# A change to a kernel

A Trainium2 kernel in Tile. Each change is traced through the code before it is run; then its result is given, and at the end why.

## The inputs

From the reference program:

~~~python
D_MODEL = 1024
BATCH = 1
SEQ = 512
DEPTH = 1
EPS = 1e-6
A_GROUPS = 8
A_GROUP_DIM = D_MODEL // A_GROUPS
A_WIDTH = A_GROUPS * A_GROUP_DIM
CHUNK = 128
B_HEADS = 8
B_HEAD_DIM = D_MODEL // 16
B_V_DIM = 2 * B_HEAD_DIM
QK_WIDTH = B_HEADS * 2 * B_HEAD_DIM
B_WIDTH = B_HEADS * B_V_DIM
Q_BLOCK = 128
IN_COLS = 2 * A_WIDTH + 2 * QK_WIDTH + B_WIDTH
N_GROUPS = 4
EXPERTS_PER_GROUP = 8
N_EXPERTS = N_GROUPS * EXPERTS_PER_GROUP
TOP_K = 2
D_EXPERT = D_MODEL // 4
MOE_BLOCK = 128
CHUNK_2 = 64
SB_BLOCK = 128
DN_HEADS = 4
DN_DK = 128
DN_DV = 128
DN_CONV = 4
SB_HEADS = 8
SB_DH = 64
DN_WIDTH = DN_HEADS * DN_DV
SB_WIDTH = SB_HEADS * SB_DH
N_BRANCH = 2
A_QKV1 = 2 * DN_HEADS * DN_DK + DN_WIDTH
A_Z1 = A_QKV1 + DN_WIDTH
A_B1 = A_Z1 + DN_HEADS
A_A1 = A_B1 + DN_HEADS
B_QKV1 = A_A1 + 3 * SB_WIDTH
B_Z1 = B_QKV1 + SB_WIDTH
G1 = B_Z1 + N_BRANCH * D_MODEL
PROJ_WIDTH = G1
_drawn_inputs = setup_inputs
def setup_inputs(seed=0):
    out = dict(first_inputs(seed))
    for name, value in second_inputs(seed + 1).items():
        if name != "x":
            out[name + "_2"] = value
    return out
def setup_inputs(seed=0):
    import zlib
    import numpy as np
    out = dict(_drawn_inputs(seed))
    spreads = {}
    factors = {'v_norm_g': 3.841,
     'b_s': 3.051,
     'q_norm_g': 4.395,
     'k_norm_g': 2.943,
     'lambda_k1': 5.281,
     'lambda_q2': 5.657,
     'sub_norm_g': 4.047,
     'b_gate': 3.865,
     'b_rg': 6.009,
     'b_re': 4.889,
     'norm_gain_2': 5.877,
     'b_gate_2': 8.0,
     'dn_out_gain_2': 8.0,
     'sb_q_gain_2': 8.0,
     'sb_k_gain_2': 8.0}
    for name, (base, spread) in spreads.items():
        noise = np.random.default_rng([zlib.crc32(name.encode()), seed]).standard_normal(out[name].shape)
        drawn = base * np.exp(spread * noise) if base else spread * noise
        out[name] = __import__('jax').numpy.asarray(drawn.astype(out[name].dtype))
    for name, factor in factors.items():
        out[name] = (out[name] * factor).astype(out[name].dtype)
    return out
~~~

## The kernel

This version passes the check below. Parts that the changes do not touch are left out, as marked.

~~~python
import math
from contextlib import ExitStack, contextmanager, nullcontext
import concourse.bass as bass
import concourse.tile as tile
from concourse import mybir
from concourse._compat import with_exitstack
from concourse.masks import make_identity
F = mybir.dt.float32
R = mybir.dt.float32r
I32 = mybir.dt.int32
BF = mybir.dt.bfloat16
AF = mybir.ActivationFunctionType
OP = mybir.AluOpType
AX = mybir.AxisListType
PSUM = bass.MemoryType.PSUM
P = 128
# ... lines 17 to 23 left out
    K.tc.cur_priority = value
    yield
    K.tc.cur_priority = old
def rsqrt_newton(K, out, src, scale, n, tag):
    eng = K.nc.vector
# ... lines 29 to 31 left out
    eng.tensor_scalar(v, src, scale, EPS, op0=OP.mult, op1=OP.add)
    ti = t.bitcast(I32)
    eng.tensor_scalar(ti, v.bitcast(I32), 1, None, op0=OP.logical_shift_right)
    eng.tensor_scalar(y.bitcast(I32), ti, -1.0, float(0x5F3759DF), op0=OP.mult, op1=OP.add)
    for it in range(3):
        eng.scalar_tensor_tensor(t, y, -0.5, y, op0=OP.mult, op1=OP.mult)
        eng.tensor_mul(t, t, v)
        last = eng.scalar_tensor_tensor(out if it == 2 else y, t, 1.5, y, op0=OP.add, op1=OP.mult)
# ... lines 40 to 54 stand in the diff
    return parts
def dense(K, xs, W, n0, nk, evac, name, stationary="x", width=512, hook=None):
    nc = K.nc
    raws = load_w(K, W, n0, width, nk, name, hook)
    acc = [K.psd.tile([P, 512], F, name=f"acc_{name}_{t}", tag="acc") for t in range(4)]
    for k in range(0, nk, 2):
        wH = K.wp.tile([P, 2, width], R, name=f"wH_{name}_{k}", tag="wH", bufs=K.nwh)
        wL = K.wp.tile([P, 2, width], R, name=f"wL_{name}_{k}", tag="wL", bufs=K.nwh)
        split_plain(K, wH, wL, raws[k // 4][:, k % 4:k % 4 + 2], nc.gpsimd if k // 2 in K.pool_split else None)
        for kk in range(2):
            d = k + kk
            H, L = xs(d)
            for t in range(4):
                ts = slice(t * P, t * P + P)
                s, e = d == 0, d == nk - 1
                if stationary == "x":
                    nc.tensor.matmul(acc[t][:, :width], H[:, ts], wH[:, kk], start=s, stop=False)
                    nc.tensor.matmul(acc[t][:, :width], H[:, ts], wL[:, kk], start=False, stop=False)
# ... lines 73 to 79 left out
def transpose_x(K, x, rcol, gcol, hs, name):
    nc = K.nc
    src = [K.t8.tile([P, 4, 512], F, name=f"xn_{name}{n}", tag="t8") for n in range(2)]
# ... lines 83 to 85 left out
    for d in range(8):
        ps = K.psb.tile([P, 512], F, name=f"psT_{name}_{d}", tag="b", bufs=3)
        for t in range(4):
            nc.tensor.transpose(ps[:, t * P:t * P + P], src[d // 4][:, t, (d % 4) * P:(d % 4) * P + P], K.ident)
        H, L = hs(d)
        split_scaled(K, H, L, ps, gcol[:, d:d + 1])
def row_rms(K, src, out, name, both=False):
    nc = K.nc
    ss = K.sm.tile([P, 4, 2], F, name=f"ss_{name}", tag="ss")
    for t in range(4):
        for half in range(2):
            junk = K.sp.tile([P, 512], F, name=f"junk_{name}_{half}_{t}", tag=("junk", "jo")[half if both else 0],
                             bufs=(2, 1)[half if both else 0])
            if both and half:
                nc.vector.tensor_tensor_reduce(out=junk, in0=src[half][:, t], in1=src[half][:, t], op0=OP.mult, op1=OP.add,
                                               scale=1.0, scalar=0.0, accum_out=ss[:, t, half:half + 1])
# ... lines 102 to 116 left out
        K.c_off[key] = (cols, off)
        off += n
    ps = K.psb.tile([P, P], F, name=f"ps_cc{name}", tag="b", bufs=3)
    nc.tensor.transpose(ps, rows, K.ident)
    nc.vector.tensor_copy(cols, ps)
def consts_early(K, I):
    K.ident = K.cp.tile([P, P], F, name="ident")
    make_identity(K.nc, K.ident)
    K.c_off = {}
# ... lines 126 to 128 left out
    K.cc = colf
# ... lines 130 to 142 left out
def alibi(K):
    nc = K.nc
    base_i = K.sp.tile([P, 512], I32, name="base_i", tag="junk", bufs=2)
    nc.gpsimd.iota(base_i, [[1, 512]], base=-384, channel_multiplier=-1)
    base = K.cp.tile([P, 512], F, name="alibi")
# ... lines 148 to 151 left out
def neg_lambda(K, I):
    nc = K.nc
    lamv = K.sp.tile([P, 4, 64], F, name="lamv", tag="junk", bufs=2)
    for j, nm in enumerate(("lambda_q1", "lambda_k1", "lambda_q2", "lambda_k2")):
        nc.sync.dma_start(lamv[:, j], I[nm].to_broadcast((P, 64)))
    lp = K.sm.tile([P, 2, 64], F, name="lamp")
    nc.vector.tensor_mul(lp, lamv[:, 0::2], lamv[:, 1::2])
# ... lines 159 to 164 stand in the diff
def first_attention(K, I, hs, filler):
    nc = K.nc
    w_in = I["w_in"][0]
    base = K.alibi
    def load_half(hh):
        tok = {}
        ssq = {}
        for nm, n0 in (("q", 2048), ("k", 3072)):
            T = K.t8.tile([P, 4, 512], F, name=f"{nm}tok{hh}", tag="t8")
            ss = K.sm.tile([P, 4, 8], F, name=f"ss{nm}{hh}")
            def ev(t, acc, T=T, ss=ss, nm=nm):
                nc.scalar.copy(T[:, t], acc)
                junk = K.sp.tile([P, 512], F, name=f"jk{nm}{hh}{t}", tag="junk", bufs=2)
                nc.scalar.activation(junk, acc, AF.Square)
                nc.vector.tensor_reduce(ss[:, t], junk.rearrange("p (g d) -> p g d", d=64), axis=AX.X, op=OP.add)
            K.pool_split = (0, 1) if (nm, hh) == ("q", 0) else ()
            dense(K, hs, w_in, n0 + 512 * hh, 8, ev, f"{nm}{hh}")
# ... lines 182 to 190 left out
        V = K.t8.tile([P, 4, 512], F, name=f"vtok{hh}", tag="t8")
# ... lines 192 to 198 left out
    def scores(hh, j, Q, Kt):
        h = 4 * hh + j
        cs = slice(j * P, j * P + P)
        qk = K.t8r.tile([P, 4, 512], R, name=f"qkT{h}", tag="t8r")
        for i, (src, g) in enumerate(((Q, "gq"), (Kt, "gk"))):
# ... lines 204 to 213 left out
        for b in range(4):
# ... lines 215 to 217 left out
            for i, (u, w) in enumerate(((0, 2), (0, 3), (1, 2))):
                for c in range(2):
                    rs = slice(64 * c, 64 * c + 64)
# ... lines 221 to 235 left out
    def mix(st, V, O):
        h, cs, s, rec, coef, offs = st
        pso = K.psb.tile([P, 4, P], F, name=f"pso{h}", tag="ob", bufs=1)
        for b in range(4):
# ... lines 240 to 245 left out
            aT = K.sp.tile([P, 4, P], F, name=f"aT{h}_{b}", tag="aT", bufs=2)
# ... lines 247 to 253 left out
    def finish(hh, O):
        ss = K.sm.tile([P, 4, 4], F, name=f"sso{hh}")
        for t in range(4):
            junk = K.sp.tile([P, 512], F, name=f"jo{hh}{t}", tag="jo", bufs=1)
            nc.scalar.activation(junk, O[:, t], AF.Square)
            nc.vector.tensor_reduce(ss[:, t], junk.rearrange("p (g d) -> p g d", d=P), axis=AX.X, op=OP.add)
        r = K.sm.tile([P, 16], F, name=f"ro{hh}")
        rsqrt_newton(K, r, ss.rearrange("p a b -> p (a b)"), 1.0 / P, 16, f"o{hh}")
        for t in range(4):
            v = O[:, t].rearrange("p (g d) -> p g d", d=P)
            nc.vector.tensor_mul(v, v, r[:, 4 * t:4 * t + 4].unsqueeze(2).to_broadcast((P, 4, P)))
    def yb_half(hh, O):
        H = K.t8.tile([P, 4, 512], R, name=f"ybH{hh}", tag="t8")
        L = K.t8.tile([P, 4, 512], R, name=f"ybL{hh}", tag="t8")
# ... lines 268 to 275 left out
    for hh in range(2):
# ... lines 277 to 279 left out
        if True:
            O = K.t8.tile([P, 4, 512], F, name=f"otok{hh}", tag="t8")
# ... lines 282 to 289 left out
        K.tc.cur_priority = p0 + 20000
# ... lines 291 to 296 left out
        V = K.t8.tile([P, 4, 512], F, name=f"va{n}", tag="t8")
# ... lines 298 to 300 left out
            junk = K.sp.tile([P, 512], F, name=f"jva{n}{t}", tag="junk", bufs=2)
# ... lines 302 to 318 left out
        ps = K.psb.tile([P, 4, P], F, name=f"pswsT{q}", tag="b", bufs=3)
# ... lines 320 to 335 left out
        H = K.t8.tile([P, 4, 512], R, name=f"yaH{n}", tag="t8")
        L = K.t8.tile([P, 4, 512], R, name=f"yaL{n}", tag="t8")
# ... lines 338 to 364 left out
        H = K.t8.tile([P, 4, 512], R, name=f"mH_{bkey}{n}", tag="t8")
        L = K.t8.tile([P, 4, 512], R, name=f"mL_{bkey}{n}", tag="t8")
# ... lines 367 to 372 left out
def first_block(K, I, dbg):
# ... lines 374 to 377 left out
        t = K.t8.tile([P, 4, 512], F, name=f"x{half}", tag="t8")
# ... lines 379 to 382 left out
    K.alibi = alibi(K)
# ... lines 384 to 386 left out
    for half in range(2):
        h.append((K.t8.tile([P, 4, 512], R, name=f"hH{half}", tag="t8"),
                  K.t8.tile([P, 4, 512], R, name=f"hL{half}", tag="t8")))
# ... lines 390 to 404 left out
def out_and_logits(K, I, m, xr):
    nc = K.nc
    wr = K.cp.tile([P, 8, 36], F, name="wr")
    K.br = K.cp.tile([P, 36], F, name="br")
# ... lines 409 to 414 left out
    gg = K.t8r.tile([P, 2, 1024], F, name="g2b", tag="t8r")
    K.g2b = gg[:, 0]
    nc.scalar.dma_start(K.g2b, I["norm2_g"].to_broadcast((P, 1024)))
    G2 = K.t8r.tile([P, 2, 1024], F, name="G2", tag="t8r")
    K.Gs = [G2[:, 0], G2[:, 1], gg[:, 1]]
    for G in K.Gs:
        nc.gpsimd.memset(G, 0.0)
    K.h2d = K.dp.tile([512, 1024], F, name="x1d")
    K.ss2 = K.sm.tile([P, 4, 2], F, name="ss_n2")
    K.pre = {}
    def prefetch(e):
        K.pre[e] = moe_weights(K, I, e)
    x1, K.lgh = [], []
    for n in range(2):
        xo = K.t8.tile([P, 4, 512], F, name=f"x1_{n}", tag="t8")
# ... lines 430 to 447 left out
        for t in range(4):
            junk = K.sp.tile([P, 512], F, name=f"jn2{n}{t}", tag="jo", bufs=1)
            nc.scalar.activation(junk, xo[:, t], AF.Square, accum_out=K.ss2[:, t, n:n + 1])
# ... lines 451 to 457 left out
        psl = [K.psd.tile([P, 512], F, name=f"pslog{n}{t}", tag="acc") for t in range(4)]
        for d in range(4):
            for t in range(4):
                nc.tensor.matmul(psl[t][:, :36], xT[:, d, t * P:t * P + P], wr[:, 4 * n + d], start=(d == 0), stop=(d == 3))
        for t in range(4):
            if n:
                with K.tc.issue_after(rdone.ins):
                    nc.vector.tensor_add(lgh[:, t], K.lgh[:, t], psl[t][:, :36])
# ... lines 466 to 472 stand in the diff
    nc, V = K.nc, K.nc.vector
    it = K.sp.tile([P, 2, P], I32, name="it", tag="junk", bufs=2)
    nc.gpsimd.iota(it[:, 0], [[1, P]], base=0, channel_multiplier=0)
    nc.gpsimd.iota(it[:, 1, 0:1], [[0, 1]], base=0, channel_multiplier=1)
    nc.gpsimd.iota(it[:, 1, 1:9], [[1, 8]], base=-8, channel_multiplier=0)
    K.slot = K.cp.tile([P, P], F, name="slot")
    V.tensor_copy(K.slot, it[:, 0])
    K.pj = K.cp.tile([P, 9], F, name="pj")
    V.tensor_copy(K.pj, it[:, 1, 0:9])
    pf = K.pj[:, 0:1]
# ... lines 483 to 489 stand in the diff
    K.ustr = K.cp.tile([P, 2, P], BF, name="ustr")
    V.tensor_sub(K.ustr[:, 0], K.uinc, K.ident)
    V.tensor_copy(K.ustr[:, 1], K.ones)
    K.JJ = K.cp.tile([P, 64], F, name="JJ")
    V.tensor_add(K.JJ, K.ident[:, 0:64], K.ident[:, 64:128])
def router(K):
# ... lines 496 to 499 left out
    def tmp(*shape):
        nonlocal off
        n = 1
        for v in shape:
            n *= v
        a = scr[:, off:off + n]
        off += n
        if len(shape) == 2:
            a = a.rearrange("p (a b) -> p a b", b=shape[1])
        elif len(shape) == 3:
            a = a.rearrange("p (a b c) -> p a b c", b=shape[1], c=shape[2])
        return a
    V = nc.vector
    def bc(a, shape):
        return a.to_broadcast((P,) + shape)
# ... lines 515 to 520 left out
        V.tensor_reduce(mx, src, axis=AX.X, op=OP.max)
        V.tensor_tensor(oh, src, bc(mx.unsqueeze(3), (4, g, n)), op=OP.is_equal)
        V.tensor_mul(oh, oh, bc(jf[:, :n].unsqueeze(1).unsqueeze(1), (4, g, n)))
        V.tensor_reduce(fi, oh, axis=AX.X, op=OP.min)
        V.tensor_tensor(oh, oh, bc(fi.unsqueeze(3), (4, g, n)), op=OP.is_equal)
# ... lines 526 to 531 left out
    V.scalar_tensor_tensor(le2, oh1, NEG, le, op0=OP.mult, op1=OP.add)
# ... lines 533 to 535 left out
    E1, E2 = oh1, oh2
    V.tensor_mul(E1, E1, bc(og.unsqueeze(3), (4, 4, 8)))
    V.tensor_mul(E2, E2, bc(og.unsqueeze(3), (4, 4, 8)))
    M = K.sm.tile([P, 5, 32], BF, name="Mcount")
    Mv = M[:, 0:4].rearrange("p t e -> p (t e)")
    E1f, E2f = (a.rearrange("p t g e -> p (t g e)") for a in (E1, E2))
    V.tensor_add(Mv, E1f, E2f)
    pre = K.sm.tile([P, 5, 32], BF, name="precount")
    V.memset(pre[:, 0], 0.0)
    for t in range(4):
        V.tensor_add(pre[:, t + 1], pre[:, t], M[:, t])
    psp = K.psb.tile([P, 5, 32], F, name="pspos", tag="b", bufs=3)
    nc.tensor.matmul(psp[:, 0:4], K.ustr[:, 0], M[:, 0:4], start=True, stop=False)
    nc.tensor.matmul(psp[:, 0:4], K.ustr[:, 1], pre[:, 0:4], start=False, stop=True)
    nc.tensor.matmul(psp[:, 4], K.ustr[:, 1], pre[:, 4], start=True, stop=True)
    K.posm = K.cp.tile([P, 4, 32], F, name="posm")
# ... lines 552 to 581 stand in the diff
    K.mxi = K.cp.tile([P, 1], I32, name="mxi")
    V.tensor_copy(K.mxi, mxc)
    eg = tmp(4, 4)
    with K.tc.issue_after(done):
        V.tensor_sub(eg, lg[:, :, 0:4], bc(gm, (4, 4)))
    nc.scalar.activation(eg, eg, AF.Exp)
    gate = tmp(4)
    V.tensor_reduce(gate, eg, axis=AX.X, op=OP.add)
    V.reciprocal(gate, gate)
    d12, e2 = tmp(4, 4), tmp(4)
    with K.tc.issue_after(done):
        V.tensor_sub(d12, m2, m1)
    V.tensor_mul(d12, d12, og)
    V.tensor_reduce(e2, d12, axis=AX.X, op=OP.add)
    nc.scalar.activation(e2, e2, AF.Exp)
# ... lines 597 to 617 stand in the diff
        def src(w):
            return I[w][0][bass.ds(e, 1)].rearrange("o a b -> (o a) b")
        nm = "d"
    else:
        def src(w):
            return I[w][0][e]
        nm = str(e)
    w13 = []
    for q in range(2):
        t = K.t8.tile([P, 4, 512], F, name=f"w13_{nm}_{q}", tag="t8")
        for j, w in enumerate(("w1", "w3")):
            nc.sync.dma_start(t[:, :, 256 * j:256 * j + 256],
                              src(w)[512 * q:512 * q + 512, :].rearrange("(p c) n -> p c n", p=P))
        w13.append(t)
    if dyn or e % 3 == 2:
        w2 = K.wp.tile([P, 2, 1024], F, name=f"w2_{nm}", tag="raw", bufs=K.nraw)
    else:
        w2 = K.t8.tile([P, 2, 1024], F, name=f"w2_{nm}", tag="t8")
    nc.sync.dma_start(w2, src("w2").rearrange("(c p) n -> p c n", p=P))
    return w13, w2
def gather_rows(K, G, idx):
# ... lines 639 to 652 stand in the diff
        for d in range(4):
            nc.tensor.transpose(ps[:, d].rearrange("p a b -> p (a b)"), G[:, 512 * q + d:512 * q + 512:4], K.ident)
        H, L = S[:, 4 * q:4 * q + 4, :, 0], S[:, 4 * q:4 * q + 4, :, 1]
# ... lines 656 to 668 stand in the diff
                st = S[:, d, j].rearrange("p a b -> p (a b)")
                nc.tensor.matmul(a, st, wH[:, kk], start=(d == 0), stop=False)
                mm = nc.tensor.matmul(a, st, wL[:, kk], start=False, stop=(d == 7))
        K.last_in = mm
        if mid is not None and k == 2:
            with K.tc.issue_after(spl.ins), K.tc.issue_after(mm.ins):
                mid()
# ... lines 676 to 682 stand in the diff
        th = K.sp.tile([P, 2, 64], F, name=f"th{nm}{j}", tag="th", bufs=2)
        nc.scalar.activation(th, pm[:, 0:2], AF.Tanh, scale=0.5)
        hid = K.sp.tile([P, 2, 64], F, name=f"hid{nm}{j}", tag="hid", bufs=2)
        nc.vector.scalar_tensor_tensor(th, th, 1.0, pm[:, 0:2], op0=OP.add, op1=OP.mult)
        nc.vector.scalar_tensor_tensor(hid, th, 0.5, pm[:, 2:4], op0=OP.mult, op1=OP.mult)
        out.append(hid)
    return out
def expert_out(K, po, j, hid, w2):
    for n in range(2):
# ... lines 692 to 796 stand in the diff
    K.ones = c.tile([P, P], F, name="ones")
    nc.gpsimd.memset(K.ones, 1.0)
    K.uinc = c.tile([P, P], F, name="uinc")
    nc.gpsimd.affine_select(out=K.uinc, in_=K.ones, pattern=[[1, P]], base=0, channel_multiplier=-1,
                            compare_op=OP.is_ge, fill=0.0)
    up = K.sp.tile([P, P], F, name="upper", tag="junk", bufs=2)
    nc.vector.tensor_sub(up, K.uinc, K.ident)
    K.negm = c.tile([P, 2, P], BF, name="negm")
    nc.vector.tensor_copy(K.negm[:, 0], K.ident)
    nc.vector.tensor_scalar(K.negm[:, 1], up, -NEG, NEG, op0=OP.mult, op1=OP.add)
    xi = K.sp.tile([P, 2, P], I32, name="xi", tag="jo", bufs=1)
# ... lines 808 to 812 left out
    lm = [K.sp.tile([P, 4, P], F, name=f"lm{i}", tag="aT", bufs=2) for i in range(2)]
# ... lines 814 to 818 left out
    K.mask0 = c.tile([P, 2, P], F, name="mask0")
    K.maskl = c.tile([P, 4, P // 2], F, name="maskl")
    nc.vector.tensor_copy(K.mask0[:, 0], lm[0])
    for l0, n in ((0, 4), (4, 1)):
        ps = K.psb.tile([P, n, P], F, name=f"ps_lm{l0}", tag="b", bufs=3)
# ... lines 824 to 832 left out
    K.ntri = c.tile([P, 2, P], R, name="ntri")
# ... lines 834 to 839 left out
def delta_inputs(K, I, hs, W):
# ... lines 841 to 843 left out
    for ti, nm in enumerate(("k", "q", "v")):
# ... lines 845 to 847 left out
        T = K.t8.tile([P, 4, 512], F, name=f"tok2{nm}", tag="t8")
        def ev(h, acc, nm=nm, U=U, T=T, col0=col0, ti=ti):
# ... lines 850 to 855 left out
                nc.vector.scalar_tensor_tensor(y, U[:, h, j:j + 512], K.cc("cw", 12 * j + j0), y, op0=OP.mult, op1=OP.add)
            nc.scalar.activation(th, y, AF.Tanh, scale=0.5)
            nc.vector.scalar_tensor_tensor(y, th, 1.0, y, op0=OP.add, op1=OP.mult)
            ps = K.psb.tile([P, 4, P], F, name=f"psc{nm}{h}", tag="b", bufs=3)
            for t in range(4):
                nc.tensor.transpose(ps[:, t], y[:, t * P:t * P + P], K.ident)
            dst = T[:, :, h * P:h * P + P]
            if nm == "v":
                nc.scalar.activation(dst, ps, AF.Copy, scale=0.5)
            else:
                nc.scalar.copy(dst, ps)
                nc.scalar.activation(th.rearrange("p (t d) -> p t d", d=P), ps, AF.Square)
                nc.vector.tensor_reduce(ss[:, ti, :, h], th.rearrange("p (t d) -> p t d", d=P), axis=AX.X, op=OP.add)
        K.pool_split = (0, 1) if nm == "k" else (1, 3)
        dense(K, hs, W, col0, 8, ev, f"a{nm}", stationary="w")
        tok[nm] = T
    r = K.sm.tile([P, 2, 16], F, name="rqk")
    rsqrt_newton(K, r.rearrange("p a b -> p (a b)"), ss.rearrange("p a t h -> p (a t h)"), 0.25, 32, "qk2")
    nc.vector.tensor_scalar_mul(r[:, 0], r[:, 0], 0.5)
    nc.vector.tensor_scalar_mul(r[:, 1], r[:, 1], 0.5 * 128 ** -0.5)
# ... lines 876 to 888 stand in the diff
    nc.scalar.activation(l, a, AF.Abs)
    nc.scalar.activation(l, l, AF.Exp, scale=-1.0)
    nc.scalar.activation(l, l, AF.Ln, bias=1.0)
    g = K.sm.tile([P, 4, 4], F, name="gdel")
    nc.vector.scalar_tensor_tensor(g, a, 0.0, l, op0=OP.max, op1=OP.add)
    nc.vector.scalar_tensor_tensor(g, g, -1.0, al[:, 0:1].to_broadcast((P, 4, 4)), op0=OP.mult, op1=OP.mult)
    gf = g.rearrange("p t h -> p (t h)")
    ps = K.psb.tile([P, 2, 16], F, name="psgc", tag="b", bufs=3)
# ... lines 897 to 903 left out
    nc.scalar.activation(ex, ex, AF.Exp)
# ... lines 905 to 907 left out
def delta_prep(K, t, tok, r, dg, qT, kqT):
# ... lines 909 to 918 left out
    for src, dst in ((kn, kT), (qn, qT[:, t])):
        ps = K.psb.tile([P, 4, P], F, name=f"pskT{t}", tag="b", bufs=3)
# ... lines 921 to 933 left out
    nc.scalar.activation(DL, DL, AF.Exp, scale=-1.0)
# ... lines 935 to 946 left out
    MT, T, Tt, X = (W5[:, i] for i in range(4))
# ... lines 948 to 967 left out
    def out(st, nm, tag="b", bufs=3):
        ps = K.psb.tile([P, 4, P // 2], F, name=f"ps{nm}{st['t']}_{lb}", tag=tag, bufs=bufs)
        return ps.rearrange("p h (n b) -> p h n b", b=2 ** lb)
    vs = []
    for st in sts:
        MT, T, Tt, X = (st["W5"][:, i] for i in (0, 1, 2, 3 + lb % 2))
# ... lines 974 to 981 left out
    for st, Te, To, Xe, X, Tt in vs:
# ... lines 983 to 986 left out
    for st, Te, To, Xe, X, Tt in vs:
# ... lines 988 to 994 left out
    def out(st, nm, tag="b", bufs=3):
        return K.psb.tile([P, 4, b], F, name=f"ps{nm}{st['t']}c{b}", tag=tag, bufs=bufs)
# ... lines 997 to 1001 left out
        MT, T, Tt, X = (st["W5"][:, i] for i in range(4))
# ... lines 1003 to 1016 left out
        MT, T, Tt, X = (st["W5"][:, i] for i in range(4))
# ... lines 1018 to 1038 left out
    S = None
# ... lines 1040 to 1053 left out
        po = K.psb.tile([P, 4, P], F, name=f"pso2{t}", tag="b", bufs=3)
# ... lines 1055 to 1079 left out
    for i, (src, gk) in enumerate(((Q, "gsq"), (Kt, "gsk"))):
        ps = K.psb.tile([P, 512], F, name=f"psqkb{c2}_{i}", tag="b", bufs=3)
# ... lines 1082 to 1085 left out
def stick_keep(K, h, qk):
    nc = K.nc
    hh = h % 2
    rs = slice(64 * hh, 64 * hh + 64)
    HL = K.sp.tile([P, 2, 1280], R, name=f"spHL{h}", tag="s", bufs=2)
    LS = K.sp.tile([P, 1280], F, name=f"LS{h}", tag="kbe", bufs=2)
    for i, (k0, k1) in enumerate(GROUPS):
# ... lines 1093 to 1096 left out
        for kb in range(k0, k1):
            zk = pz[:, OFFS[kb] - OFFS[k0]:OFFS[kb + 1] - OFFS[k0]]
            ks, qs = slice(kb * P, kb * P + P), slice(kb * P, 512)
# ... lines 1100 to 1104 left out
        sp = K.sp.tile([P, 512], F, name=f"sp{h}_{k0}", tag=("cth", "kT")[(3 * h + i) % 2], bufs=2)[:, :n]
# ... lines 1106 to 1111 left out
        K.ln_last = nc.scalar.activation(l, l, AF.Ln, bias=1.0)
        nc.vector.scalar_tensor_tensor(sp, z, 0.0, l, op0=OP.max, op1=OP.add)
# ... lines 1114 to 1116 left out
def stick_mix(K, h, st, po, V):
    nc = K.nc
    HL, LS = st
    hh = h % 2
    for k0, k1 in GROUPS:
# ... lines 1122 to 1138 left out
def stick(K, Q, Kt, V, zb):
    qks = {0: stick_qk(K, 0, Q, Kt)}
    st = stick_keep(K, 0, qks[0])
    for h in range(8):
# ... lines 1143 to 1148 left out
        if h % 2 == 0:
            po = K.psb.tile([P, 512], F, name=f"psob{h}", tag="ob", bufs=1)
        stick_mix(K, h, cur, po, V)
        if h % 2:
            K.nc.vector.scalar_tensor_tensor(zb[:, h // 2], po, 0.5, zb[:, h // 2], op0=OP.mult, op1=OP.mult)
def second_block(K, I, x2, x2d):
    nc = K.nc
# ... lines 1156 to 1161 stand in the diff
    for half in range(2):
        h.append((K.t8.tile([P, 4, 512], R, name=f"h3H{half}", tag="t8"),
                  K.t8.tile([P, 4, 512], R, name=f"h3L{half}", tag="t8")))
# ... lines 1165 to 1171 stand in the diff
    def sq(i, t, src):
        junk = K.sp.tile([P, 512], F, name=f"jb{i}{t}", tag="junk", bufs=2)
        nc.scalar.activation(junk, src, AF.Square)
        nc.vector.tensor_reduce(ssb[:, i, t], junk.rearrange("p (g d) -> p g d", d=64), axis=AX.X, op=OP.add)
    Q = K.t8.tile([P, 4, 512], F, name="qbtok", tag="t8")
    def evA(t, acc):
        nc.vector.tensor_copy(BA[:, t], acc[:, 0:8])
        nc.scalar.copy(Q[:, t, 0:252], acc[:, 8:260])
    def evB(t, acc):
        nc.scalar.copy(Q[:, t, 252:512], acc[:, 0:260])
        sq(0, t, Q[:, t])
    dense(K, hs, W, 2048, 8, evA, "qbA", width=260)
    dg = delta_gates(K, I, BA)
    dense(K, hs, W, 2308, 8, evB, "qbB", width=260)
    qT = K.t8.tile([P, 4, 4, P], F, name="qT2", tag="t8")
    wT, kqT = (K.t8r.tile([P, 4, 4, P], F, name=nm, tag="t8r") for nm in ("wT2", "kqT2"))
    p0 = K.tc.cur_priority
    K.tc.cur_priority = p0 + 10000
# ... lines 1190 to 1194 left out
    V = K.t8.tile([P, 4, 512], F, name="vbtok", tag="t8")
# ... lines 1196 to 1203 left out
        Z = K.t8.tile([P, 4, 512], F, name=nm, tag="t8")
# ... lines 1205 to 1209 left out
        dense(K, hs, W, n0, 8, ev, nm, stationary="w")
        return Z
    def silu2_unit(n0, nm):
        z = K.t8.tile([P, 4, 512], F, name=nm, tag="t8")
        def evz(t, acc):
            th = K.sp.tile([P, 512], F, name=f"t{nm}{t}", tag="junk", bufs=2)
            K.tanh_last = nc.scalar.activation(th, acc, AF.Tanh, scale=0.5)
            nc.vector.scalar_tensor_tensor(z[:, t], th, 1.0, acc, op0=OP.add, op1=OP.mult)
        dense(K, hs, W, n0, 8, evz, nm, stationary="w")
        return z
    za = silu2_unit(1536, "za")
    with prio(K, p0):
# ... lines 1222 to 1229 left out
        O = tok["q"]
        delta_scan(K, tok, dg, qT, wT, kqT, O)
        sso = K.sm.tile([P, 16], F, name="sso2")
        for t in range(4):
            junk = K.sp.tile([P, 512], F, name=f"jo2{t}", tag="kT", bufs=2)
# ... lines 1235 to 1247 left out
    K.tc.cur_priority = p0 + 20000
    with prio(K, p0 + 30000):
        K.pool_split = (1, 3)
        gates = {(n, br): raw_unit(4104 + 1024 * br + 512 * n, f"gr{n}{br}") for n, br in ((0, 0), (0, 1), (1, 0))}
    K.pool_split = ()
    stick(K, Q, Kt, V, zb)
    K.tc.cur_priority = p0 + 40000
    K.act_mark = K.ln_last
# ... lines 1256 to 1262 left out
    for nm, z in (("oa", za), ("ob", zb)):
        H = K.t8.tile([P, 4, 512], R, name=f"{nm}H", tag="t8")
        L = K.t8.tile([P, 4, 512], R, name=f"{nm}L", tag="t8")
# ... lines 1266 to 1269 left out
    for n in range(2):
# ... lines 1271 to 1273 left out
        ms.append(m)
    m = split_merged(K, ms, "bg2")
    out = []
    for n in range(2):
        xo = K.t8.tile([P, 4, 512], F, name=f"xo{n}", tag="t8")
        nc.gpsimd.dma_start(xo, x2d.rearrange("(t p) d -> p t d", p=P)[:, :, 512 * n:512 * n + 512])
        def ev(t, acc):
            nc.vector.tensor_add(xo[:, t], acc, xo[:, t])
        dense(K, sel(m), I["w_out_2"][0], 512 * n, 8, ev, f"o2{n}")
        out.append(xo)
    return out
@with_exitstack
def body(ctx: ExitStack, tc, I, O, dbg=None):
    K = Ctx()
# ... lines 1288 to 1294 stand in the diff
    K.t8 = ctx.enter_context(tc.tile_pool(name="t8", bufs=12))
    K.t8r = ctx.enter_context(tc.tile_pool(name="t8r", bufs=2))
    K.psd = ctx.enter_context(tc.tile_pool(name="psd", bufs=4, space=PSUM))
    K.psb = ctx.enter_context(tc.tile_pool(name="psb", bufs=3, space=PSUM))
    K.dp = ctx.enter_context(tc.tile_pool(name="dp", bufs=1, space=bass.MemoryType.DRAM))
    def tok(ap):
        return ap.rearrange("(t p) d -> p t d", p=P)
    def load(name):
        xs = []
        for n in range(2):
            xo = K.t8.tile([P, 4, 512], F, name=f"ld{n}", tag="t8")
            nc.sync.dma_start(xo, tok(I[name])[:, :, 512 * n:512 * n + 512])
            xs.append(xo)
# ... lines 1308 to 1311 left out
    with ExitStack() as s1:
        K.sm = s1.enter_context(tc.tile_pool(name="sm", bufs=1))
        K.sp = s1.enter_context(tc.tile_pool(name="sp", bufs=2))
# ... lines 1315 to 1327 left out
    K.sm = ctx.enter_context(tc.tile_pool(name="sm2", bufs=1))
    K.sp = ctx.enter_context(tc.tile_pool(name="sp2", bufs=2))
# ... lines 1330 to 1351 left out
~~~

## The check

Each version is built for the chip and then run in the instruction-level simulator with its race detector on. The run must end, and the outputs must be finite and agree with the reference within bounds. A version can fail by a data race, a semaphore race, a deadlock, NaN or inf, wrong values, a read of memory that it has not written, or a refusal by the build. The simulator fills memory that was never written with NaN and refuses most reads of bytes that still belong to an earlier tile. Tile gives a tile its slot at its first write; tiles of one tag take their slots in the order in which the code first writes them, while other ready work may be reordered; a deadlock over slots is found when the kernel is built.

## Change 1, to the kernel above

~~~diff
--- before.py
+++ after.py
@@ -40,15 +40,17 @@
     return last
 def split_scaled(K, H, L, src, gain):
     K.nc.scalar.activation(H, src, AF.Copy, scale=gain)
-    K.nc.vector.scalar_tensor_tensor(L, src, gain, H.bitcast(F), op0=OP.mult, op1=OP.subtract)
+    return K.nc.vector.scalar_tensor_tensor(L, src, gain, H.bitcast(F), op0=OP.mult, op1=OP.subtract)
 def split_plain(K, H, L, src, eng=None):
-    K.nc.scalar.copy(H, src)
+    with K.tc.issue_after(K.h_after.ins) if K.h_after is not None else nullcontext():
+        K.last_h = K.nc.scalar.copy(H, src)
     return (eng or K.nc.vector).tensor_sub(L, src, H.bitcast(F))
 def load_w(K, W, n0, width, nk, name, hook=None):
     parts = []
     for q in range(0, nk, 4):
         raw = K.wp.tile([P, 4, width], F, name=f"raw_{name}_{q}", tag="raw", bufs=K.nraw)
-        K.nc.sync.dma_start(raw, W[q * P:(q + 4) * P, n0:n0 + width].rearrange("(c p) n -> p c n", p=P))
+        with K.tc.issue_after(K.load_after.ins) if K.load_after is not None else nullcontext():
+            K.nc.sync.dma_start(raw, W[q * P:(q + 4) * P, n0:n0 + width].rearrange("(c p) n -> p c n", p=P))
         parts.append(raw)
         if q == 0 and hook is not None:
             hook()
@@ -159,6 +161,10 @@
     ls = K.sm.tile([P, 2], F, name="lams")
     nc.vector.tensor_reduce(ls, lp, axis=AX.X, op=OP.add)
     nc.scalar.activation(ls, ls, AF.Exp)
+    K.alog = K.cp.tile([P, 2, 4], F, name="alog")
+    for j, nm in enumerate(("a_log_2", "dt_bias_2")):
+        nc.sync.dma_start(K.alog[:, j], I[nm].to_broadcast((P, 4)))
+    nc.scalar.activation(K.alog[:, 0], K.alog[:, 0], AF.Exp)
     nlam = K.sm.tile([P, 1], F, name="nlam")
     nc.vector.scalar_tensor_tensor(nlam, ls[:, 1:2], -0.2, ls[:, 0:1], op0=OP.add, op1=OP.subtract)
     return nlam
@@ -466,7 +472,10 @@
             else:
                 nc.scalar.copy(lgh[:, t], psl[t][:, :36])
         K.lgh = lgh
-        nc.sync.dma_start(K.h2d.rearrange("(t p) d -> p t d", p=P)[:, :, 512 * n:512 * n + 512], xo)
+        for q in range(0, 4, 2):
+            xg = K.sp.tile([P, 2, 512], F, name=f"x1g{n}{q}", tag="aT", bufs=2)
+            nc.gpsimd.tensor_mul(xg, xo[:, q:q + 2], K.g2b[:, 512 * n:512 * n + 512].unsqueeze(1).to_broadcast((P, 2, 512)))
+            nc.sync.dma_start(K.h2d.rearrange("(t p) d -> p t d", p=P)[:, q:q + 2, 512 * n:512 * n + 512], xg)
         x1.append(xo)
     return x1
 def router_consts(K):
@@ -483,7 +492,7 @@
     K.mh = K.cp.tile([P, 2], F, name="mh")
     V.tensor_scalar(K.mh[:, 0:1], pf, 64.0, None, op0=OP.is_lt)
     V.tensor_scalar(K.mh[:, 1:2], pf, 64.0, None, op0=OP.is_ge)
-    K.Cb = K.cp.tile([P, 4, 16, 7], BF, name="Cb")
+    K.Cb = K.cp.tile([P, 4, 16, 11], BF, name="Cb")
     V.tensor_copy(K.Cb[:, :, :, 0], pf.unsqueeze(2).to_broadcast((P, 4, 16)))
     for t in range(4):
         V.memset(K.Cb[:, t, :, 1], float(t - 32))
@@ -552,30 +561,40 @@
     big = tmp(4, 32)
     V.tensor_scalar(big.rearrange("p t e -> p (t e)"), Mv, -1.0e6, 1.0e6, op0=OP.mult, op1=OP.add)
     V.tensor_add(K.posm, big, psp[:, 0:4])
-    V.tensor_copy(K.Cb[:, :, :, 2:4], E2.rearrange("p t g e -> p t (g e)").rearrange("p t (k j) -> p t k j", j=2))
+    def parts(src, out, n, eng):
+        for i in range(3):
+            eng.tensor_copy(out(i), src if n is None else bc(src.unsqueeze(2), (4, n)))
+            if i < 2:
+                eng.tensor_sub(src, src, out(i) if n is None else out(i)[:, :, 0])
     rp = tmp(4)
     nc.gpsimd.tensor_copy(rp, r2)
-    for i in range(3):
-        nc.gpsimd.tensor_copy(K.Cb[:, :, :, 4 + i], bc(rp.unsqueeze(2), (4, 16)))
-        if i < 2:
-            nc.gpsimd.tensor_sub(rp, rp, K.Cb[:, :, 0, 4 + i])
+    parts(rp, lambda i: K.Cb[:, :, :, 2 + i], 16, nc.gpsimd)
     K.gi = K.cp.tile([P, 16], I32, name="gi")
-    K.ti = K.cp.tile([P, 16], I32, name="ti")
     K.rs = K.cp.tile([P, 16], F, name="rslot")
-    def dispatch(k0, nk):
-        psd = K.psb.tile([P, nk, 7], F, name=f"psdisp{k0}", tag="b", bufs=3)
+    K.cs = K.cp.tile([P, 16], F, name="cslot")
+    K.rd = K.cp.tile([P, 2, 16], F, name="rdup")
+    def dispatch(k0, nk, c0, c1):
+        nco = c1 - c0
+        psd = K.psb.tile([P, nk, nco], F, name=f"psdisp{k0}_{c0}", tag="b", bufs=3)
         for k in range(k0, k0 + nk):
-            D = K.sp.tile([P, 4, 2, 64], BF, name=f"D{k}", tag="junk", bufs=2)
-            V.tensor_tensor(D, K.posm[:, :, 2 * k:2 * k + 2].unsqueeze(3).to_broadcast((P, 4, 2, 64)),
-                            K.slot[:, 0:64].unsqueeze(1).unsqueeze(1).to_broadcast((P, 4, 2, 64)), op=OP.is_equal)
+            D = one_hot(K, k)
             for t in range(4):
-                nc.tensor.matmul(psd[:, k - k0], D[:, t].rearrange("p a b -> p (a b)"), K.Cb[:, t, k],
+                nc.tensor.matmul(psd[:, k - k0], D[:, t].rearrange("p a b -> p (a b)"), K.Cb[:, t, k, c0:c1],
                                  start=(t == 0), stop=(t == 3))
-        sb = K.sm.tile([P, nk, 7], F, name=f"sbd{k0}")
-        V.tensor_copy(sb, psd)
-        return slot_index(K, sb, K.gi[:, k0:k0 + nk], K.ti[:, k0:k0 + nk], K.rs[:, k0:k0 + nk], nk, f"{k0}")
+        sb = K.sm.tile([P, nk, nco], F, name=f"sbd{k0}_{c0}")
+        last = V.tensor_copy(sb, psd)
+        ks = slice(k0, k0 + nk)
+        if c0 == 0:
+            last = slot_index(K, sb, K.gi[:, ks], K.rs[:, ks], nk, f"{k0}")
+            dup_rows(K, K.rd[:, :, ks], K.rs[:, ks], f"{k0}")
+        if c1 == 11:
+            w = K.sm.tile([P, nk, 2], F, name=f"sw{k0}")
+            V.tensor_reduce(w, sb[:, :, 5 - c0:11 - c0].rearrange("p k (j i) -> p k j i", i=3), axis=AX.X, op=OP.add)
+            V.tensor_scalar(w[:, :, 0], w[:, :, 0], K.mh[:, 0:1], None, op0=OP.mult)
+            V.scalar_tensor_tensor(K.cs[:, ks], w[:, :, 1], K.mh[:, 1:2], w[:, :, 0], op0=OP.mult, op1=OP.add)
+        return last
     K.dispatch = dispatch
-    done = dispatch(0, 2).ins
+    done = dispatch(0, 2, 0, 5).ins
     mxc = tmp(1)
     with K.tc.issue_after(done):
         V.tensor_reduce(mxc, psp[:, 4], axis=AX.X, op=OP.max)
@@ -597,21 +616,38 @@
     den = tmp(4)
     V.tensor_scalar_add(den, e2, 1.0)
     V.reciprocal(den, den)
-    K.cw = K.cp.tile([P, 2, 4], F, name="cw")
-    V.tensor_mul(K.cw[:, 0], gate, den)
-    V.tensor_mul(K.cw[:, 1], K.cw[:, 0], e2)
-def slot_index(K, sb, gi, ti, rs, nk, nm):
+    cw = tmp(2, 4)
+    V.tensor_mul(cw[:, 0], gate, den)
+    V.tensor_mul(cw[:, 1], cw[:, 0], e2)
+    K.ce = K.cp.tile([P, 4, 32], F, name="ce")
+    c2 = tmp(4, 32)
+    for i, (o, E) in enumerate(((K.ce, E1), (c2, E2))):
+        V.tensor_mul(o, E.rearrange("p t g e -> p t (g e)"), bc(cw[:, i].unsqueeze(2), (4, 32)))
+    V.tensor_add(K.ce, K.ce, c2)
+    V.tensor_copy(c2, K.ce)
+    parts(c2.rearrange("p t (k j) -> p t k j", j=2), lambda i: K.Cb[:, :, :, 5 + i:11:3], None, V)
+def one_hot(K, k):
+    D = K.sp.tile([P, 4, 2, 64], BF, name=f"D{k}", tag="junk", bufs=2)
+    K.nc.vector.tensor_tensor(D, K.posm[:, :, 2 * k:2 * k + 2].unsqueeze(3).to_broadcast((P, 4, 2, 64)),
+                              K.slot[:, 0:64].unsqueeze(1).unsqueeze(1).to_broadcast((P, 4, 2, 64)), op=OP.is_equal)
+    return D
+def slot_index(K, sb, gi, rs, nk, nm):
     V = K.nc.vector
-    f = K.sm.tile([P, 2, nk], F, name=f"sidx{nm}")
-    V.scalar_tensor_tensor(f[:, 0], sb[:, :, 1], 128.0, sb[:, :, 0], op0=OP.mult, op1=OP.add)
-    V.tensor_scalar(f[:, 0], f[:, 0], 1.0, 4096.0, op0=OP.mult, op1=OP.add)
-    V.tensor_copy(gi, f[:, 0])
-    V.tensor_add(rs, sb[:, :, 4], sb[:, :, 5])
-    V.tensor_add(rs, rs, sb[:, :, 6])
-    V.tensor_scalar(f[:, 1], sb[:, :, 2], K.mh[:, 0:1], None, op0=OP.mult)
-    V.scalar_tensor_tensor(f[:, 1], sb[:, :, 3], K.mh[:, 1:2], f[:, 1], op0=OP.mult, op1=OP.add)
-    V.scalar_tensor_tensor(f[:, 1], f[:, 0], 2.0, f[:, 1], op0=OP.mult, op1=OP.add)
-    return V.tensor_copy(ti, f[:, 1])
+    f = K.sm.tile([P, nk], F, name=f"sidx{nm}")
+    V.scalar_tensor_tensor(f, sb[:, :, 1], 128.0, sb[:, :, 0], op0=OP.mult, op1=OP.add)
+    V.tensor_scalar(f, f, 1.0, 4096.0, op0=OP.mult, op1=OP.add)
+    last = V.tensor_copy(gi, f)
+    V.tensor_add(rs, sb[:, :, 2], sb[:, :, 3])
+    V.tensor_add(rs, rs, sb[:, :, 4])
+    return last
+def dup_rows(K, rd, rs, nm):
+    nc = K.nc
+    ps = K.psb.tile([P, 2, rs.shape[1]], F, name=f"psrd{nm}", tag="b", bufs=3)
+    for j in range(2):
+        for h in range(2):
+            nc.tensor.matmul(ps[64 * h:64 * h + 64, j], K.ident[:, 64 * j:64 * j + 64], rs, start=True, stop=True,
+                             tile_position=(0, 64 * h))
+    nc.vector.tensor_copy(rd, ps)
 def moe_weights(K, I, e, dyn=False):
     nc = K.nc
     if dyn:
@@ -639,14 +675,8 @@
     K.nc.gpsimd.indirect_dma_start(out=G, out_offset=None, in_=K.h2d[:, :],
                                    in_offset=bass.IndirectOffsetOnAxis(ap=idx, axis=0),
                                    bounds_check=511, oob_is_err=False)
-def scatter_rows(K, Y, idx):
-    K.nc.gpsimd.indirect_dma_start(out=K.yd[:, :], out_offset=bass.IndirectOffsetOnAxis(ap=idx, axis=0),
-                                   in_=Y, in_offset=None, bounds_check=1023, oob_is_err=False)
-def pack_rows(K, G, rs, nm):
-    nc = K.nc
-    for q in range(2):
-        h = slice(512 * q, 512 * q + 512)
-        nc.vector.scalar_tensor_tensor(G[:, h], G[:, h], rs, K.g2b[:, h], op0=OP.mult, op1=OP.mult)
+def pack_rows(K, G, nm):
+    nc = K.nc
     S = K.sp.tile([P, 8, 2, 2, 64], R, name=f"S{nm}", tag="s", bufs=2)
     for q in range(2):
         ps = K.psb.tile([P, 4, 2, 64], F, name=f"psG{nm}{q}", tag="b", bufs=3)
@@ -656,13 +686,14 @@
         nc.scalar.copy(H, ps)
         nc.vector.tensor_sub(L, ps, H.bitcast(F))
     return S
-def expert_in(K, S, js, w13, nm, mid=None):
+def expert_in(K, S, js, w13, rd, nm, mid=None):
     nc = K.nc
     acc = [K.psd.tile([P, 512], F, name=f"acc_e{nm}{j}", tag="acc") for j in js]
     for k in range(0, 8, 2):
         wH = K.wp.tile([P, 2, 512], R, name=f"ewH{nm}_{k}", tag="wH", bufs=K.nwh)
         wL = K.wp.tile([P, 2, 512], R, name=f"ewL{nm}_{k}", tag="wL", bufs=K.nwh)
-        K.last_split = spl = split_plain(K, wH, wL, w13[k // 4][:, k % 4:k % 4 + 2])
+        K.last_split = spl = split_plain(K, wH, wL, w13[k // 4][:, k % 4:k % 4 + 2],
+                                         nc.gpsimd if k // 2 in K.pool_split else None)
         for kk in range(2):
             d = k + kk
             for a, j in zip(acc, js):
@@ -676,7 +707,7 @@
     out = []
     for a, j in zip(acc, js):
         pre = K.sp.tile([P, 512], F, name=f"pre{nm}{j}", tag="bias", bufs=2)
-        nc.scalar.copy(pre, a)
+        nc.scalar.activation(pre, a, AF.Copy, scale=rd[:, j:j + 1])
         pm = K.psb.tile([P, 4, 64], F, name=f"pm{nm}{j}", tag="b", bufs=3)
         for f in range(4):
             nc.tensor.matmul(pm[:, f], pre[:, f * P:f * P + P], K.JJ, start=True, stop=True)
@@ -692,105 +723,121 @@
         for f in range(2):
             K.nc.tensor.matmul(po[n][64 * j:64 * j + 64], hid[:, f], w2[:, f, 512 * n:512 * n + 512],
                                start=(f == 0), stop=(f == 1), tile_position=(0, 64 * j))
+def slot_map(K, D, nm):
+    nc = K.nc
+    ps = K.psb.tile([P, 512], BF, name=f"psD{nm}", tag="b", bufs=3)
+    for t in range(4):
+        nc.tensor.transpose(ps[:, t * P:t * P + P], D[:, t].rearrange("p a b -> p (a b)"), K.negm[:, 0])
+    DT = K.sp.tile([P, 512], R, name=f"DT{nm}", tag="jo", bufs=1)
+    nc.scalar.copy(DT, ps)
+    return DT
+def split_out(K, po, cs, nm):
+    H, L = (K.sp.tile([P, 2, 512], R, name=f"Y{c}{nm}", tag="aT", bufs=2) for c in "HL")
+    for n in range(2):
+        split_scaled(K, H[:, n], L[:, n], po[n], cs)
+    return H, L
+def combine(K, H, L, DT, x, nm):
+    nc = K.nc
+    for t in range(4):
+        for n in range(2):
+            acc = K.psb.tile([P, 512], F, name=f"psc{nm}{t}{n}", tag=("b", "ob")[n], bufs=(3, 1)[n])
+            nc.tensor.matmul(acc, DT[:, t * P:t * P + P], H[:, n], start=True, stop=False)
+            nc.tensor.matmul(acc, DT[:, t * P:t * P + P], L[:, n], start=False, stop=True)
+            nc.vector.tensor_add(x[n][:, t], x[n][:, t], acc)
+def experts(K, S, w, rd, nm, mids):
+    hid = []
+    for j in range(2):
+        hid += expert_in(K, S, [j], w[j][0], rd, f"{nm}{j}_", mids[j])
+        if j == 0 and K.after_in is not None:
+            K.after_in()
+    po = [K.psd.tile([P, 512], F, name=f"po{nm}_{n}", tag="acc") for n in range(2)]
+    for j in range(2):
+        expert_out(K, po, j, hid[j], w[j][1])
+    return po
 def moe(K, I, x1):
     nc, tc = K.nc, K.tc
     pre = K.pre
-    for e in range(2, 5):
-        pre[e] = moe_weights(K, I, e)
+    pre[2] = moe_weights(K, I, 2)
     router(K)
-    K.yd = K.dp.tile([1024, 1024], F, name="yd")
-    def finish(po, Y, idx):
-        nc.scalar.copy(Y[:, 0:512], po[0])
-        nc.vector.tensor_copy(Y[:, 512:1024], po[1])
-        scatter_rows(K, Y, idx)
-    def out_tiles(nm):
-        po = [K.psd.tile([P, 512], F, name=f"po{nm}_{n}", tag="acc") for n in range(2)]
-        Y = K.sp.tile([P, 1024], F, name=f"Y{nm}", tag="aT", bufs=2)
-        return po, Y
     for k in range(2):
         gather_rows(K, K.Gs[k], K.gi[:, k:k + 1])
-    K.dispatch(2, 4)
+    overflow(K, I, K.Gs[2], x1)
+    K.dispatch(2, 4, 0, 11)
     gather_rows(K, K.Gs[2], K.gi[:, 2:3])
-    Ss = {}
+    Ss, DTs = {}, {}
     def pack(k):
-        Ss[k] = pack_rows(K, K.Gs[k % 3], K.rs[:, k:k + 1], str(k))
+        Ss[k] = pack_rows(K, K.Gs[k % 3], str(k))
         if k + 3 < 16:
             gather_rows(K, K.Gs[k % 3], K.gi[:, k + 3:k + 4])
     pack(0)
+    K.after_in = None
     for k in range(16):
-        ws, hid = [], []
-        for j in range(2):
-            e = 2 * k + j
-            w13, w2 = pre[e] if e in pre else moe_weights(K, I, e)
-            mid = (lambda: pack(k + 1)) if j and k < 15 else None
-            hid += expert_in(K, Ss[k], [j], w13, f"{e}_", mid)
-            ws.append(w2)
-            if e in (0, 2):
-                with tc.issue_after(K.last_split.ins):
-                    K.dispatch(6 + 5 * (e // 2), 5)
-        po, Y = out_tiles(str(k))
-        with tc.issue_after(K.last_in.ins) if k == 15 else nullcontext():
-            for j in range(2):
-                expert_out(K, po, j, hid[j], ws[j])
-        finish(po, Y, K.ti[:, k:k + 1])
-    x2 = []
-    for n in range(2):
-        xo = K.t8.tile([P, 4, 512], F, name=f"x2_{n}", tag="t8")
-        nc.sync.dma_start(xo, K.h2d.rearrange("(t p) d -> p t d", p=P)[:, :, 512 * n:512 * n + 512])
-        x2.append(xo)
-    overflow(K, I, K.Gs[0], out_tiles, finish)
-    yv = K.yd.rearrange("(t p i) d -> t p i d", p=P, i=2)
-    for t in range(4):
-        y = K.t8.tile([P, 2, 1024], F, name=f"yl{t}", tag="t8")
-        nc.sync.dma_start(y, yv[t])
-        for n in range(2):
-            for i in range(2):
-                nc.vector.scalar_tensor_tensor(x2[n][:, t], y[:, i, 512 * n:512 * n + 512], K.cw[:, i, t:t + 1],
-                                               x2[n][:, t], op0=OP.mult, op1=OP.add)
-    return x2
-def overflow(K, I, G, out_tiles, finish):
+        w = [pre[e] if e in pre else moe_weights(K, I, e) for e in (2 * k, 2 * k + 1)]
+        def mid(j):
+            if j == 0:
+                if k < 2:
+                    K.dispatch(6 + 5 * k, 5, 0, 11)
+                if k == 1:
+                    K.dispatch(0, 2, 5, 11)
+            else:
+                if k < 15:
+                    pack(k + 1)
+                DTs[k] = slot_map(K, one_hot(K, k), f"{k}")
+        po = experts(K, Ss[k], w, K.rd[:, :, k], f"{k}", [lambda: mid(0), lambda: mid(1)])
+        H, L = split_out(K, po, K.cs[:, k:k + 1], f"{k}")
+        if k < 15:
+            K.after_in = lambda H=H, L=L, k=k: combine(K, H, L, DTs[k], x1, f"{k}")
+        else:
+            combine(K, H, L, DTs[k], x1, f"{k}")
+    return x1
+def overflow(K, I, G, x1):
     nc, tc = K.nc, K.tc
+    V = nc.vector
     pd = K.dp.tile([32, P, 4, 2], F, name="posd")
-    both = K.sp.tile([P, 32, 4, 2], F, name="posb", tag="ovf", bufs=1)
-    nc.vector.tensor_copy(both[:, :, :, 0], K.posm.rearrange("p t e -> p e t"))
-    nc.vector.tensor_copy(both[:, :, :, 1].rearrange("p (k j) t -> p k j t", j=2),
-                          K.Cb[:, :, :, 2:4].rearrange("p t k j -> p k j t"))
     rv = nc.values_load(K.mxi[0:1, 0:1], min_val=0, max_val=512)
     with tc.If(rv > 64):
+        both = K.sp.tile([P, 32, 4, 2], F, name="posb", tag="ovf", bufs=1)
+        V.tensor_copy(both[:, :, :, 0], K.posm.rearrange("p t e -> p e t"))
+        V.tensor_copy(both[:, :, :, 1], K.ce.rearrange("p t e -> p e t"))
         nc.sync.dma_start(pd.rearrange("e p t i -> p e t i"), both)
         roff = K.cp.tile([P, 1], F, name="roff")
-        nc.vector.memset(roff, -64.0)
+        V.memset(roff, -64.0)
         with tc.For_i(0, 4) as r:
             with tc.For_i(0, 32) as e:
                 pe = K.sp.tile([P, 4, 2], F, name="pe", tag="ovp", bufs=1)
                 nc.sync.dma_start(pe, pd[bass.ds(e, 1)].rearrange("o p t i -> (o p) t i"))
-                nc.vector.tensor_scalar(pe[:, :, 0], pe[:, :, 0], roff, None, op0=OP.add)
-                C = K.sp.tile([P, 4, 7], BF, name="ovC", tag="ovC", bufs=1)
-                nc.vector.tensor_copy(C[:, :, 4:7], K.Cb[:, :, 0, 4:7])
-                nc.vector.tensor_copy(C[:, :, 0:2], K.Cb[:, :, 0, 0:2])
-                nc.vector.tensor_copy(C[:, :, 2], pe[:, :, 1])
-                nc.vector.tensor_copy(C[:, :, 3], pe[:, :, 1])
-                D = K.sp.tile([P, 4, P], BF, name="ovD", tag="aT", bufs=2)
-                nc.vector.tensor_tensor(D, pe[:, :, 0:1].to_broadcast((P, 4, P)),
-                                        K.slot.unsqueeze(1).to_broadcast((P, 4, P)), op=OP.is_equal)
-                ps = K.psb.tile([P, 1, 7], F, name="ovps", tag="b", bufs=3)
+                V.tensor_scalar(pe[:, :, 0], pe[:, :, 0], roff, None, op0=OP.add)
+                C = K.sp.tile([P, 4, 8], BF, name="ovC", tag="ovC", bufs=1)
+                V.tensor_copy(C[:, :, 0:5], K.Cb[:, :, 0, 0:5])
+                for i in range(3):
+                    V.tensor_copy(C[:, :, 5 + i], pe[:, :, 1])
+                    V.tensor_sub(pe[:, :, 1], pe[:, :, 1], C[:, :, 5 + i])
+                D = K.sp.tile([P, 4, 2, 64], BF, name="ovD", tag="junk", bufs=2)
+                V.tensor_tensor(D.rearrange("p t a b -> p t (a b)"), pe[:, :, 0:1].to_broadcast((P, 4, P)),
+                                K.slot.unsqueeze(1).to_broadcast((P, 4, P)), op=OP.is_equal)
+                ps = K.psb.tile([P, 1, 8], F, name="ovps", tag="b", bufs=3)
                 for t in range(4):
-                    nc.tensor.matmul(ps[:, 0], D[:, t], C[:, t], start=(t == 0), stop=(t == 3))
-                sb = K.sm.tile([P, 1, 7], F, name="ovsb")
-                nc.vector.tensor_copy(sb, ps)
+                    nc.tensor.matmul(ps[:, 0], D[:, t].rearrange("p a b -> p (a b)"), C[:, t], start=(t == 0), stop=(t == 3))
+                sb = K.sm.tile([P, 1, 8], F, name="ovsb")
+                V.tensor_copy(sb, ps)
                 gi = K.sm.tile([P, 1], I32, name="ovgi")
-                ti = K.sm.tile([P, 1], I32, name="ovti")
                 rs = K.sm.tile([P, 1], F, name="ovrs")
-                slot_index(K, sb, gi, ti, rs, 1, "ov")
+                slot_index(K, sb, gi, rs, 1, "ov")
+                rd = K.sm.tile([P, 2, 1], F, name="ovrd")
+                dup_rows(K, rd, rs, "ov")
+                cs = K.sm.tile([P, 1], F, name="ovcs")
+                V.tensor_reduce(cs, sb[:, 0, 5:8], axis=AX.X, op=OP.add)
                 gather_rows(K, G, gi)
-                S = pack_rows(K, G, rs, "ov")
+                S = pack_rows(K, G, "ov")
                 w13, w2 = moe_weights(K, I, e, dyn=True)
-                hid = expert_in(K, S, [0, 1], w13, "ov")
-                po, Y = out_tiles("ov")
+                hid = expert_in(K, S, [0, 1], w13, rd[:, :, 0], "ov")
+                po = [K.psd.tile([P, 512], F, name=f"poov_{n}", tag="acc") for n in range(2)]
                 for j in range(2):
                     expert_out(K, po, j, hid[j], w2)
-                finish(po, Y, ti)
-            nc.vector.tensor_scalar(roff, roff, -128.0, None, op0=OP.add)
+                DT = slot_map(K, D, "ov")
+                H, L = split_out(K, po, cs, "ov")
+                combine(K, H, L, DT, x1, "ov")
+            V.tensor_scalar(roff, roff, -128.0, None, op0=OP.add)
 def consts2(K):
     nc = K.nc
     c = K.cp
@@ -876,13 +923,10 @@
     return tok, r
 def delta_gates(K, I, BA):
     nc = K.nc
-    al = K.sm.tile([P, 2, 4], F, name="alog")
-    nc.scalar.dma_start(al[:, 0], I["a_log_2"].to_broadcast((P, 4)))
-    nc.scalar.dma_start(al[:, 1], I["dt_bias_2"].to_broadcast((P, 4)))
+    al = K.alog
     beta = K.sm.tile([P, 4, 4], F, name="beta")
     nc.scalar.activation(beta, BA[:, :, 0:4], AF.Tanh, scale=0.5)
     nc.vector.tensor_scalar(beta, beta, 0.5, 0.5, op0=OP.mult, op1=OP.add)
-    nc.scalar.activation(al[:, 0], al[:, 0], AF.Exp)
     a = K.sm.tile([P, 4, 4], F, name="adt")
     nc.vector.tensor_add(a, BA[:, :, 4:8], al[:, 1:2].to_broadcast((P, 4, 4)))
     l = K.sm.tile([P, 4, 4], F, name="lsp")
@@ -1156,6 +1200,7 @@
     W = I["w_in_2"][0]
     r3 = K.sm.tile([P, 4], F, name="r3")
     row_rms(K, x2, r3, "n3")
+    K.h_after = K.sq_last
     for n in range(2):
         nc.sync.dma_start(x2d.rearrange("(t p) d -> p t d", p=P)[:, :, 512 * n:512 * n + 512], x2[n])
     h = []
@@ -1165,7 +1210,7 @@
     hs = sel(h)
     transpose_x(K, x2, r3, K.cc("g3", 0, 8), hs, "h3")
     tok, r = delta_inputs(K, I, hs, W)
-    K.pool_split = ()
+    K.pool_split, K.load_after, K.h_after = (), None, None
     BA = K.sm.tile([P, 4, 8], F, name="BA")
     bt = {}
     ssb = K.sm.tile([P, 2, 4, 8], F, name="ssb")
@@ -1288,7 +1333,7 @@
     K.tc, K.nc = tc, tc.nc
     nc = tc.nc
     K.nraw, K.nwh = 2, 2
-    K.act_mark = None
+    K.act_mark = K.load_after = K.h_after = None
     K.pool_split = ()
     K.cp = ctx.enter_context(tc.tile_pool(name="cp", bufs=1))
     K.wp = ctx.enter_context(tc.tile_pool(name="wp", bufs=2))
~~~

### Trace

1. The diff in order.
 - `split_plain` and `load_w` gain optional `issue_after`; `split_scaled` returns its instruction.
 - `alog` moves to `cp` and is loaded in `neg_lambda`.
 - `h2d` now receives `xo` times `g2b`, through `x1g` (tag "aT", 2 slots).
 - `Cb` goes from 7 to 11 columns.
 - `dispatch` takes a column range `c0, c1` and fills, in some calls, `gi`, `rs`, `rd` and, in some calls, `cs`; `ti` goes.
 - `K.cw` becomes `ce`, with three BF parts in `Cb` columns 5 to 10.
 - `one_hot`, `dup_rows`, `slot_map`, `split_out`, `combine` and `experts` are new; `yd`, the scatter and `K.ti` go.
 - `moe` is reordered; `overflow` now runs before the expert loop.
 - `second_block` sets and clears `h_after`.

2. `K.load_after = K.h_after = None` is set in `body`, so the first block takes `nullcontext()`. `second_block` sets `K.h_after = K.sq_last`; the assignment of `sq_last` would be in the omitted lines of `row_rms`, so it is undecided here and nothing is rested on it.

3. `alog`: both halves are loaded by DMA and `alog[:, 0]` gets its `Exp` once in `neg_lambda`. `delta_gates` loses its own `Exp`, so the exponential is applied once. Closed.

4. `x1g`: `gpsimd.tensor_mul` has all operands in SBUF, so the rule in the Trainium skill's PSUM page that GpSimd cannot touch PSUM is not met. q = 0, 2 for n = 0, 1 covers rows 0 to 3 of both halves of `h2d`. `pack_rows` drops its `g2b` factor, so the gain is still applied once. The row factor `rs` moves to `pre` as `rd[:, j:j + 1]`, before Tanh, and the input product is linear, so this agrees.

5. `Cb` columns: 0 and 1 hold the index, `2 + i` for i = 0, 1, 2 gives 2 to 4 from `rp`, and `5 + i:11:3` gives {5, 8}, {6, 9}, {7, 10} for the two experts. The reduction `sb[:, :, 5 - c0:11 - c0]` rearranged as `(j i)` with i = 3 sums 5, 6, 7 and 8, 9, 10. With `c0 = 5` it reads 0:6 of a 6-wide tile. Indices agree. `dispatch(0, 2, 0, 5)` is called before columns 5 to 10 are written, but reads only 0 to 4. Closed.

6. `dup_rows`: lhsT is `ident[:, 64j:64j + 64]`, K = 128, M = 64, and the output starts at partition 64h, matching `tile_position=(0, 64 * h)`. Slot row `64j + p` lands on partitions p and 64 + p of column j. `start=True` on separate columns clears bits and not data, as the Trainium skill's PSUM page states, and nothing accumulates. The operands are legal.

7. `slot_map`: a BF `[P, 512]` PSUM tile is 1024 bytes, and the identity `K.negm[:, 0]` is BF. Each transpose writes 128 contiguous 2-byte elements, an even run at a 4-byte start. `scalar.copy` into R on SBUF follows. Closed.

8. PSUM slots: psd 4 + "b" 3 + "ob" 1 = 8 banks. In `experts` the sequence is one acc for j = 0, one for j = 1, then two `po`: 4 slots, each read by its evacuation before reuse. `combine` alternates "b" and "ob", each read by one `tensor_add`. No cycle appears.

9. SBUF slots: "jo" has one slot. `DT` for k is written in mid(1) of k, while `combine` of k − 1 runs through `K.after_in` after j = 0 of k; the last read of the old DT precedes. "aT" holds H and L of k − 1, read by that same combine before `split_out` of k. At `overflow`, t8 carries x1 (2), experts 0 and 1 (3 each, given prefetching of both in omitted lines), expert 2 (2): 10; `w13_d` takes 2 more, making 12 of 12. Its w2 goes to "raw". It fits on that count.

10. Who writes `K.cs`, and before which read? The only writer is in `dispatch`:
 `if c1 == 11:` ... `V.scalar_tensor_tensor(K.cs[:, ks], ...)`.
 The calls in program order:
 - in `router`: `dispatch(0, 2, 0, 5)`, c1 = 5, so no `cs` write;
 - in `moe`: `K.dispatch(2, 4, 0, 11)`, writing `cs[:, 2:6]`;
 - k = 0, mid(0): `K.dispatch(6 + 5 * k, 5, 0, 11)`, writing `cs[:, 6:11]`; the test `if k == 1:` is false;
 - k = 1, mid(0): `dispatch(11, 5, 0, 11)`, writing `cs[:, 11:16]`, then `K.dispatch(0, 2, 5, 11)`, writing `cs[:, 0:2]`.

11. The reads, by hand. Trip k = 0: `po = experts(...)` runs mid(0) and mid(1) and returns; then `split_out(K, po, K.cs[:, 0:1], "0")` is traced. Column 0 has had no write: the sole writer of 0:2 is traced inside `experts` of trip k = 1. Trip k = 1: columns 0 and 1 are written in mid(0), so column 1 is in time. Middle trip k = 7 reads column 7, written at k = 0. Last trip k = 15 reads column 15, written at k = 1. Only column 0 is early.

12. Could scheduling or an earlier line save column 0? Dependencies follow code order, so the later write becomes a write after that read, never its source. `K.cs = K.cp.tile([P, 16], F, name="cslot")` has no memset, and `overflow` writes its own `ovcs`. No other printed line writes `K.cs`, and `K.cp` has its own slot for that name, so no earlier tile's value stands there. The read is certain on every schedule.

13. Consequence: `split_scaled` issues `scalar.activation(H, src, AF.Copy, scale=gain)` with an unwritten `[128, 1]` gain on all partitions. The memory holds the NaN fill, so H, L, and then `x1` through `combine(0)` would all become NaN.

14. Remaining: the removed reload of `x2` from `h2d` is replaced by x1 kept live and updated in place; each `tensor_add` is on VectorE with one PSUM input. `Gs[2]` used in `overflow` is gathered again afterwards for k = 2. These close.

15. Weighing: no other fault is established by the printed lines. The early read of `K.cs[:, 0:1]` happens on every schedule and is met at the end of the first expert pair. Its nature is a read of never-written bytes; NaN on the way is what follows from it. The forecast is a failure by a read of unwritten memory, with the NaN report as the close alternative.

Verdict before the run: it reads memory that it has not written, or goes out of bounds (chance of passing: 4 in 100).

### Result

The version read memory that it had not written, or went out of bounds.

~~~text
RuntimeError: Attempt to read data for sbuf tensor cslot_4389 (id: 494) accessed memory that's uninitialized
~~~

## Trying a fix

Steps 10 to 12 found this fault: the message's `cslot` is the name of `K.cs`, whose column 0 `split_out` reads in trip 0. The suffix 4389 and id 494 are build labels. The repair needs `K.dispatch(0, 2, 5, 11)` in trip 0.

~~~diff
--- before.py
+++ after.py
@@ -778,5 +778,5 @@
                 if k < 2:
                     K.dispatch(6 + 5 * k, 5, 0, 11)
-                if k == 1:
+                if k == 0:
                     K.dispatch(0, 2, 5, 11)
             else:
~~~

`router` fills `Cb` columns 5 to 10 before trip 0, so the moved call writes `cs` columns 0 and 1 before the first `split_out`. Columns 2 to 15 were already in time. Trip 0 now builds 7 one-hot tiles in the 2 "junk" slots and 3 PSUM tiles in turn in tag "b", all released by ready work. The main risk is a second fault in `combine` or later, which the stopped run never reached. Chance of passing: 77 in 100.

The patched version passed the check.

The pass confirms that column 0 of `K.cs` now has its writer before `split_out` in trip 0; the patched version was not run on a chip. It cures the fault and gives up no part of the change; the call could also stand in `moe` before the loop. The forecast's 7 one-hot tiles and 3 PSUM tiles are counts of `mid(0)` alone: `DTs[k] = slot_map(K, one_hot(K, k), f"{k}")` adds an eighth one-hot in trip 0, and further "b" tiles follow there.

## Why change 1 failed

The deciding rule comes from the message and the check's text: a version can fail by a read of memory that was never written, and this read of `cslot` was refused. Tile takes dependencies from code order, so outside a `For_i` body a later write cannot feed an earlier read.

Before the change no such tile existed. `K.cw` was filled whole at the end of `router` and applied after all experts, and each `dispatch` took all 7 columns of `Cb` for its pairs at once.

On a chip (not run) it would be harmful by the code: the outputs of experts 0 and 1 would be scaled by leftover SBUF bytes and added into `x1`.

The trace in hindsight. Steps 10 to 12 decided it and hold: the call list, the trips run by hand, and the test of whether a memset or scheduling could supply column 0.

The NaN outcome of step 13 was not run, because the read itself was refused.

Step 2 leaves `sq_last` undecided on left-out lines, and the t8 sum in step 9 rests on prefetches in left-out lines. The patched version keeps those lines and passed the check, so neither doubt hid a failure in the simulator.

To carry over. When a call that filled a tile is split into column ranges or moved under a loop condition, list for each column the trip that writes it and the trip that first reads it, beginning with trip 0.
